# A change to a kernel

A Trainium2 kernel in Tile. Each change is traced through the code before it is run; then its result is given, and at the end why.

## The inputs

From the reference program:

~~~python
D_MODEL = 1024
BATCH = 1
SEQ = 256
DEPTH = 1
GRID_W = 64
CTX_LEN = 256
RET_HEADS = 8
RET_QK_DIM = 64
RET_V_DIM = 128
RET_QK_WIDTH = RET_HEADS * RET_QK_DIM
RET_V_WIDTH = RET_HEADS * RET_V_DIM
CHUNK = 128
ROPE_BASE = 10000.0
FOURIER_GROUPS = 4
FOURIER_GROUP_DIM = 128
FOURIER_WIDTH = FOURIER_GROUPS * FOURIER_GROUP_DIM
Q_OFF = 0
K_OFF = Q_OFF + RET_QK_WIDTH
V_OFF = K_OFF + RET_QK_WIDTH
G_OFF = V_OFF + RET_V_WIDTH
F_OFF = G_OFF + RET_V_WIDTH
IN_COLS = F_OFF + FOURIER_WIDTH
N_BRANCHES = 2
FFN_DIM = 2816
CONV_W = 3
N_MOD = 6
EPS = 1e-6
CHUNK_2 = 64
RMS_EPS = 1e-6
RW_HEADS = 8
RW_HEAD_DIM = 64
RW_WIDTH = RW_HEADS * RW_HEAD_DIM
RW_DECAY_LORA = 64
RW_AAA_LORA = 64
RW_GATE_LORA = 128
RW_GN_EPS = 64e-5
ML_HEADS = 4
ML_HEAD_DIM = 128
ML_WIDTH = ML_HEADS * ML_HEAD_DIM
ML_CONV = 4
ML_NORM_EPS = 1e-5
N_BRANCH = 2
PEER_HEADS = 8
PEER_KEYS = 128
PEER_EXPERTS = PEER_KEYS * PEER_KEYS
PEER_QDIM = 256
PEER_HALF = PEER_QDIM // 2
PEER_TOPK = 16
def setup_inputs(seed=0):
    out = dict(first_inputs(seed))
    for name, value in second_inputs(seed + 1).items():
        if name != "x":
            out[name + "_2"] = value
    return out
def setup_inputs(seed=0):
    import zlib
    import numpy as np
    out = dict(_drawn_inputs(seed))
    spreads = {}
    factors = {'b_mod': 2.731,
     'b_branch_gate': 36.556,
     'conv_b': 6.423,
     'norm1_g_2': 2.767,
     'rw_a0_2': 3.164,
     'rw_k_k_2': 64.0,
     'rw_k_a_2': 4.749,
     'rw_gn_w_2': 41.584,
     'rw_gn_b_2': 41.92,
     'ml_conv_q_b_2': 59.304,
     'ml_conv_k_b_2': 63.312,
     'ml_b_i_2': 64.0,
     'ml_norm_w_2': 39.84,
     'gate_b_2': 7.488,
     'norm2_g_2': 25.536,
     'final_g_2': 7.718}
    for name, (base, spread) in spreads.items():
        noise = np.random.default_rng([zlib.crc32(name.encode()), seed]).standard_normal(out[name].shape)
        drawn = base * np.exp(spread * noise) if base else spread * noise
        out[name] = __import__('jax').numpy.asarray(drawn.astype(out[name].dtype))
    for name, factor in factors.items():
        out[name] = (out[name] * factor).astype(out[name].dtype)
    return out
~~~

## The kernel

This version passes the check below. Parts that the changes do not touch are left out, as marked.

~~~python
import math
from contextlib import ExitStack
import numpy as np
import concourse.bass as bass
import concourse.tile as tile
from concourse import mybir
from concourse._compat import with_exitstack
F32 = mybir.dt.float32
F32R = mybir.dt.float32r
BF16 = mybir.dt.bfloat16
U32 = mybir.dt.uint32
AF = mybir.ActivationFunctionType
ALU = mybir.AluOpType
AX = mybir.AxisListType
PSUM = bass.MemoryType.PSUM
P = 128
T = 256
D = 1024
KT = D // P
NB = T // P
RH = 8
FFN = 2816
NUP = 11
TOPK = 16
PH = 8
START = "ssssmqmfmqmxnlnnn" + "f" + "hssss" + "c" + "qfqfqf"
NUPS = (11, 11, 11, 11)
BESIDE = (("v", 1), ("o", 1), ("q", 1), ("k", 2), ("g0", 2), ("g1", 2), ("g2", 1), ("g3", 1))
EPS = 1e-6
def _blob(parts):
    cols, off, arrs = {}, 0, []
    for name, a in parts:
        a = np.asarray(a, np.float32)
        full = np.zeros((P, int(np.prod(a.shape[1:]))), np.float32)
        full[: a.shape[0]] = a.reshape(a.shape[0], -1)
        cols[name] = (off, a.shape)
        off += full.shape[1]
        arrs.append(full)
    return np.ascontiguousarray(np.concatenate(arrs, axis=1)), cols
def _consts1():
    p = np.arange(P)
    t = np.arange(T)
    inv = (np.float32(10000.0) ** (-np.arange(16, dtype=np.float32) / np.float32(16))).astype(np.float32)
    row = (t // 64).astype(np.float32)
    col = (t % 64).astype(np.float32)
    ang = np.concatenate([row[:, None] * inv, col[:, None] * inv], axis=-1).astype(np.float32)
    cos = np.cos(ang).astype(np.float32).T[p % 32]
    sin = np.sin(ang).astype(np.float32).T[p % 32]
    rot = np.zeros((P, P), np.float32)
    for m in range(P):
        if m % 64 < 32:
            rot[m + 32, m] = -1.0
        else:
            rot[m - 32, m] = 1.0
    al = 2 * np.pi * np.outer(t, t) / T
    dl = np.concatenate([np.cos(al)[:, :129], np.sin(al)[:, 1:128]], axis=1) / 16.0
    ad = 2 * np.pi * np.outer(p, p) / P
    dd = np.concatenate([np.cos(ad), -np.sin(ad), np.sin(ad)], axis=1) / math.sqrt(P)
    global _DFT
    _DFT = np.ascontiguousarray(np.concatenate([dl[:P], dl[P:], dd], axis=1).astype(np.float32))
    c = np.arange(384)[None, :] - 128 - p[:, None]
    return [
        ("rot", rot), ("cos", cos), ("sin", sin),
        ("toepa", np.maximum(c, 0)), ("toepb", np.maximum(-c, 0)),
        ("ip1", np.tile(t + 1, (P, 1))), ("rev", np.tile(T - t, (P, 1))),
    ]
def _consts2():
    p = np.arange(P)
    t = np.arange(T)
    same = (p[:, None] // 64) == (p[None, :] // 64)
# ... lines 71 to 88 left out
    return [
# ... lines 90 to 94 left out
        ("reset", np.tile((t % 64 != 0), (P, 1))),
        ("causal", p[:, None] <= p[None, :]),
    ]
def _cols(v):
    return np.asarray(v).reshape(-1, P).T
# ... lines 100 to 112 left out
def _vec2(i):
    g = lambda n: i[n + "_2"][0]
    parts = [
        ("n1g", _cols(g("norm1_g"))), ("mu", _cols(g("rw_mu"))), ("w0", _cols(g("rw_w0"))),
        ("a0", _cols(g("rw_a0"))), ("kk", _cols(g("rw_k_k"))), ("ka", _cols(g("rw_k_a"))),
        ("rk", _cols(g("rw_r_k").reshape(-1))), ("gnw", _cols(g("rw_gn_w"))), ("gnb", _cols(g("rw_gn_b"))),
        ("cqw", np.stack([_cols(g("ml_conv_q_w")[j]) for j in range(4)], axis=1)), ("cqb", _cols(g("ml_conv_q_b"))),
        ("ckw", np.stack([_cols(g("ml_conv_k_w")[j]) for j in range(4)], axis=1)), ("ckb", _cols(g("ml_conv_k_b"))),
        ("mnw", _cols(g("ml_norm_w"))), ("gb", _cols(g("gate_b"))), ("n2g", _cols(g("norm2_g"))),
        ("bi", g("ml_b_i").reshape(4, 1)), ("bf", g("ml_b_f").reshape(4, 1)),
    ]
    return parts
def _chunks(w, width=512):
    k, n = w.shape
    return np.ascontiguousarray(w.reshape(k // P, P, n // width, width).transpose(2, 1, 0, 3))
def _layout(i):
# ... lines 129 to 132 left out
    io = np.ascontiguousarray(np.stack([np.eye(P), np.ones((P, P)), np.ones((P, P)), np.tile(np.arange(P), (P, 1))], axis=1).astype(np.float32))
# ... lines 134 to 157 left out
    return a, (v1c, k1c), v2c
def pulls(work, n):
    def f():
        for _ in range(n):
            next(work, None)
    return f
class _Slots:
    def __init__(self, pool, classes):
        self.pool = pool
        self.classes = sorted(classes)
        self.free_ = {c: [f"s{c}_{i}" for i in range(n)] for c, n in classes}
        self.at = {}
    def __call__(self, shape, name, dt=F32):
        n = int(np.prod(shape[1:])) * 4
        c = next(c for c, _ in self.classes if c >= n)
        tag = self.free_[c].pop(0)
        t = self.pool.tile(shape, dt, tag=tag, name=name)
        self.at[name] = (c, tag)
        return t
    def free(self, *names):
        for n in names:
            c, tag = self.at.pop(n)
            self.free_[c].append(tag)
class _Builder:
    def __init__(self, tc, a, v1c, v2c, out, dbg):
        self.tc, self.nc, self.a, self.out, self.dbg = tc, tc.nc, a, out, dbg
        self.v1c, self.v2c = v1c, v2c
        self.busy = False
        self.ahead = []
    def dump(self, name, ap):
        if self.dbg is not None and name in self.dbg:
            self.nc.sync.dma_start(self.dbg[name], ap)
    def ps(self, name, dt=F32):
        return self.pp.tile([P, 512], dt, tag="b", name=name, bufs=4)
    def psd(self, name):
        return self.pp.tile([P, 512], F32, tag="d", name=name, bufs=4)
    def tmp(self, shape, name, dt=F32):
        n = int(np.prod(shape[1:]))
        tag, bufs = next(x[1:] for x in ((64, "t0", 8), (256, "t1", 6), (512, "t2", 4)) if x[0] >= n)
        return self.tp.tile(shape, dt, tag=tag, name=name, bufs=bufs)
    def split(self, src, h, l):
        self.nc.scalar.copy(h, src)
        self.nc.vector.tensor_sub(l, src, h.bitcast(F32))
    def weights(self, src, n=512, kts=2):
        nc = self.nc
        w = kts * n
        v = lambda t: t[:, :w].rearrange("p (k n) -> p k n", k=kts)
        wf = v(self.wp.tile([P, 1024], F32, tag="wf", name="wf", bufs=4))
        wh = v(self.wp.tile([P, 1024], F32R, tag="wh", name="wh", bufs=3))
        wl = v(self.wp.tile([P, 1024], F32R, tag="wl", name="wl", bufs=3))
        nc.sync.dma_start(wf, src)
        self.split(wf, wh, wl)
        return wh, wl
    def mm_b(self, ps, w, xs, k0, kts, c0, start, stop, n=P):
        nc, (xh, xl), (wh, wl) = self.nc, xs, w
        for k in range(kts):
            s, e = start and k == 0, stop and k == kts - 1
            p, q = wh[:, k, c0:c0 + n], wl[:, k, c0:c0 + n]
            nc.tensor.matmul(ps, p, xh[:, k0 + k, :], start=s, stop=False, skip_group_check=True)
            nc.tensor.matmul(ps, p, xl[:, k0 + k, :], start=False, stop=False, skip_group_check=True)
            nc.tensor.matmul(ps, q, xh[:, k0 + k, :], start=False, stop=e, skip_group_check=True)
    def mm_a(self, ps, w, xs, k0, kts, b, n, start, stop):
        nc, (xh, xl), (wh, wl) = self.nc, xs, w
        for k in range(kts):
            s, e = start and k == 0, stop and k == kts - 1
            x, y = xh[:, k0 + k, b * P:(b + 1) * P], xl[:, k0 + k, b * P:(b + 1) * P]
            nc.tensor.matmul(ps, x, wh[:, k, :n], start=s, stop=False)
            nc.tensor.matmul(ps, x, wl[:, k, :n], start=False, stop=False)
            nc.tensor.matmul(ps, y, wh[:, k, :n], start=False, stop=e)
    def lin(self, src, kts, n, bs=(), as_=(), beside=None):
        for _ in self.lin_units(src, kts, n, bs, as_, beside):
            pass
    def lin_units(self, src, kts, n, bs=(), as_=(), beside=None):
        pb = [[self.psd("psb").rearrange("p (a t) -> p a t", a=2) for _ in range(n // 256)] for _ in bs]
        pa = [[self.psd("psa") for _ in range(NB)] for _ in as_]
        st = min(1024 // n, kts)
        for k0 in range(0, kts, st):
            w = self.ahead.pop(0) if self.ahead else self.weights(src[:, k0:k0 + st], n, st)
            if beside is not None:
                beside()
            s, e = k0 == 0, k0 + st == kts
            for (x, _), pl in zip(bs, pb):
                for i in range(n // P):
                    self.mm_b(pl[i // 2][:, i % 2], w, x, k0, st, i * P, s and i % 2 == 0, e)
            for (x, _), pl in zip(as_, pa):
                for b in range(NB):
                    self.mm_a(pl[b][:, :n], w, x, k0, st, b, n, s, e)
            yield
        for (_, f), pl in zip(bs, pb):
            for i, ps in enumerate(pl):
                f(ps, 2 * i)
        for (_, f), pl in zip(as_, pa):
            for b, ps in enumerate(pl):
                f(ps[:, :n], b)
    def squares(self, xt, w=None, last=0, warm=False):
        nc = self.nc
        self.pss = self.ps("pss") if self.busy else self.psd("pss")
        for k in range(KT):
# ... lines 256 to 262 left out
            if k >= last:
                nc.tensor.matmul(self.pss[:, :T], self.ones, sq, start=k == last, stop=k == KT - 1)
            yield
    def rstd(self, xt, w=None, eps=None, sums=None):
        nc = self.nc
        if sums is None:
            sums = self.squares(xt, w, warm=w is not None)
        for _ in sums:
            pass
        ps = self.pss
        r = self.tmp([P, T], "rstd")
        nc.scalar.activation(r, ps[:, :T], AF.Sqrt, bias=self.eps if eps is None else eps, scale=1.0 / D)
        nc.vector.reciprocal(r, r)
        return r
    def norming(self, xt, r, mul, add, h, l):
        nc = self.nc
        for k in range(KT):
            t = self.tmp([P, T], "nt")
            nc.vector.scalar_tensor_tensor(t, xt[:, k], mul[:, k:k + 1], r, op0=ALU.mult, op1=ALU.mult)
            if add is None:
                self.split(t, h[:, k], l[:, k])
            else:
                s = add[:, k:k + 1]
                nc.scalar.activation(h[:, k], t, AF.Identity, bias=s)
                nc.vector.scalar_tensor_tensor(l[:, k], t, s, h[:, k].bitcast(F32), op0=ALU.add, op1=ALU.subtract)
            yield
    def normed(self, xt, r, mul, add):
        h, l = (self.hp.tile([P, KT, T], F32R, tag=i, name="hx" + i) for i in "hl")
        return (h, l), self.norming(xt, r, mul, add, h, l)
    def blob(self, src, cols, name, tag, width, queue=None):
        t = self.cp.tile([P, width], F32, tag=tag, name=name)
        (queue or self.nc.sync).dma_start(t[:, :src.shape[1]], src)
        def get(n):
            o, shp = cols[n]
            w = int(np.prod(shp[1:]))
            ap = t[:shp[0], o:o + w]
            if len(shp) == 3:
                ap = ap.rearrange("p (a b) -> p a b", a=shp[1])
            return ap
        return get
    def rope(self, dst, scale):
        nc = self.nc
        def consume(ps, n0):
            s = self.tmp([P, 2, T], "rs")
            nc.scalar.activation(s, ps, AF.Copy, scale=scale)
            pr = self.ps("psr").rearrange("p (a t) -> p a t", a=2)
            for i in range(2):
                nc.tensor.matmul(pr[:, i], self.C1("rot"), s[:, i], start=True, stop=True)
            u = self.tmp([P, 2, T], "ru")
            nc.vector.tensor_mul(u, pr, self.C1("sin")[:, None, :].to_broadcast([P, 2, T]))
            d = dst[:, n0:n0 + 2]
            nc.vector.tensor_mul(d, s, self.C1("cos")[:, None, :].to_broadcast([P, 2, T]))
            nc.vector.tensor_add(d, d, u)
        return consume
    def block1(self, xt):
        nc, tc, a, S = self.nc, self.tc, self.a, self.S
        V = self.V1
        xct = S([P, KT, T], "xct")
        ident, ones = self.ident, self.ones
        cp = self.cp
        cs = cp.tile([P, KT, 2], F32, name="cs")
        nc.scalar.activation(cs, V("cv"), AF.Silu)
        mod = cp.tile([P, 48], F32, name="mod")
        modc = cp.tile([P, 16], F32, name="modc")
        def mod_load(j, k0):
            wf = self.wp.tile([P, 1024], F32, tag="wf", name="wf", bufs=4).rearrange("p (k n) -> p k n", k=2)
            nc.sync.dma_start(wf, a["wmod"][j][:, k0:k0 + 2])
            return wf
        csh = cp.tile([P, KT, 2], F32R, name="csh")
        csl = cp.tile([P, KT, 2], F32R, name="csl")
# ... lines 333 to 377 left out
        m1 = cp.tile([P, 2, KT], F32, name="m1")
        def scales(j):
            js = slice(4 * j, 4 * j + 4)
            for i, m in enumerate((mod, modc)):
                nc.vector.scalar_tensor_tensor(m1[:, i, js], m[:, 8 + 4 * j:12 + 4 * j], 1.0, V("n1w")[:, js], op0=ALU.add, op1=ALU.mult)
# ... lines 383 to 385 left out
        lgp = cp.tile([P, 2, 4], F32, name="lgp")
        lgr = cp.tile([P, 2, 8], F32, name="lgr")
        for i, (p, d) in enumerate((("dfp", "dfr"), ("dbp", "dbr"))):
            nc.scalar.activation(lgp[:, i], V(p), AF.Exp)
            nc.scalar.activation(lgr[:, i], V(d), AF.Exp)
# ... lines 391 to 393 left out
        wctx = cp.tile([P, 2, 2, 8], F32, name="wctx")
# ... lines 395 to 398 left out
        self.fc = fc = cp.tile([P, KT], F32, name="fc")
        nc.vector.tensor_mul(fc, V("fnw"), V("fnw"))
        nc.scalar.activation(fc, fc, AF.Sqrt, bias=self.eps)
        pulls(first, 3)()
        nc.sync.dma_start(xt, a["xt"])
        r = self.rstd(xt)
        first = mod_first(2)
        pulls(first, 4)()
        scales(0)
        hc = tuple(S([P, KT, T], "hc" + i, F32R) for i in "hl")
        hx, soon = self.normed(xt, r, m1[:, 0], mod[:, 0:8])
        qt = S([P, 4, T], "qt")
        f = S([P, 2, 512], "f")
        def fcopy(ps, b):
            nc.scalar.copy(f[:, b], ps)
        gq = self.lin_units(a["win"][0], KT, 512, bs=[(hx, self.rope(qt, 0.125))])
        gf = self.lin_units(a["win"][6], KT, 512, as_=[(hx, fcopy)])
        second = mod_first(1), mod_first(3)
        work = {"s": soon, "m": second[0], "n": second[1], "q": gq, "f": gf}
        for i in START:
            if i == "x":
# ... lines 420 to 428 left out
            else:
                next(work[i], None)
        late = self.norming(xct, rc, m1[:, 1], modc[:, 0:8], *hc)
        kt = S([P, 4, T], "kt")
        kw = S([P, 2, 2, 512], "kw")
        def kctx(ps, b):
            ps = ps.rearrange("p (h d) -> p h d", h=8)
            for i in range(2):
                nc.vector.tensor_mul(kw[:, i, b].rearrange("p (h d) -> p h d", h=8), ps,
                                     wctx[:, i, b, :, None].to_broadcast([P, 8, 64]))
        units = iter(range(1000))
        def beside():
            n = next(units)
            if n < 12 or n % 2 == 0:
                next(rest, None)
        self.lin(a["win"][1], KT, 512, bs=[(hx, self.rope(kt, 1.0))], as_=[(hc, kctx)], beside=pulls(late, 2))
        S.free("xct")
        v = S([P, 2, D], "v")
        vc = S([P, 2, D], "vc")
        for j in range(2):
            def copy_to(dst, j=j):
                def f(ps, b):
                    nc.scalar.copy(dst[:, b, j * 512:(j + 1) * 512], ps)
                return f
            self.lin(a["win"][2 + j], KT, 512, as_=[(hc, copy_to(vc)), (hx, copy_to(v))], beside=beside)
        S.free("hch", "hcl")
        st = S([P, 2, 4, P], "st")
        for i in range(2):
# ... lines 457 to 461 left out
            nc.scalar.copy(st[:, i], ps)
        next(rest)
        S.free("kw", "vc")
        self.dump("qt", qt)
        self.dump("kt", kt)
        self.dump("st", st)
        stat = cp.tile([P, 2, RH, 2], F32, name="stat")
        o = S([P, 2, D], "o")
        for h in range(RH):
            rows = slice(64 * (h % 2), 64 * (h % 2) + 64)
            if h % 2 == 0:
                qd = self.tmp([P, 2, T], "qd")
                for i, n in enumerate(("ip1", "rev")):
                    nc.scalar.activation(qd[:, i], C(n), AF.Exp, scale=lgp[:, i, h // 2:h // 2 + 1])
                    nc.vector.tensor_mul(qd[:, i], qd[:, i], qt[:, h // 2])
# ... lines 477 to 479 left out
            nc.scalar.activation(e, e, AF.Exp)
            nc.vector.tensor_add(e[:, 128:256], e[:, 128:256], ident)
            ps = self.ps("pssc").rearrange("p (a t) -> p a t", a=2)
            pt = self.tmp([P, 2, T], "pt")
# ... lines 484 to 493 left out
            for b in range(2):
                bs = self.tmp([P, 6], "bs")
                nc.vector.bn_stats(bs, po[:, b * P:(b + 1) * P])
                nc.vector.bn_aggr(stat[:, b, h], bs)
            nc.scalar.copy(o[:, :, h * P:(h + 1) * P], po[:, :256].rearrange("p (b e) -> p b e", b=2))
        self.dump("o", o)
        gs = S([P, 2, D], "gs")
        for j in range(2):
            def silu(ps, b, j=j):
                nc.scalar.activation(gs[:, b, j * 512:(j + 1) * 512], ps, AF.Silu)
            self.lin(a["win"][4 + j], KT, 512, as_=[(hx, silu)], beside=beside)
        gr = S([P, KT, T], "gr")
        gf = S([P, KT, T], "gf")
        for j in range(4):
            def gates(ps, n0, j=j):
                for i in range(2):
                    n = 4 * j + n0 + i
                    nc.scalar.activation((gr if n < 8 else gf)[:, n % 8], ps[:, i], AF.Sigmoid, bias=V("bbg")[:, n:n + 1])
            self.lin(a["wbg"][j], KT, 512, bs=[(hx, gates)], beside=beside)
        foh = S([P, 4, T], "foh", F32R)
        fol = S([P, 4, T], "fol", F32R)
# ... lines 515 to 518 left out
        for g in range(4):
# ... lines 520 to 526 left out
            pz = self.ps("psz")
            for i, (w, x) in enumerate(((0, s[:, 0, :129]), (0, s[:, 1, :127]), (1, s[:, 0, 129:]), (2, s[:, 1, 127:254]))):
                o0, o1 = ((0, 129), (129, 256), (1, 128), (129, 256))[i]
                nc.tensor.matmul(pz[:, o0:o1], dd[:, w], x, start=i == 0, stop=i > 1, skip_group_check=True)
            self.split(pz[:, :T], foh[:, g], fol[:, g])
        S.free("f")
        S.free("v", "kt", "qt", "st")
        rs = cp.tile([P, 2, RH], F32, name="rs8")
        nc.scalar.activation(rs, stat[:, :, :, 1], AF.Sqrt, bias=self.eps)
        nc.vector.reciprocal(rs, rs)
        for b in range(2):
            for h in range(RH):
                hs = slice(h * P, (h + 1) * P)
                nc.vector.tensor_scalar(o[:, b, hs], o[:, b, hs], stat[:, b, h, 0:1], rs[:, b, h:h + 1],
                                        op0=ALU.subtract, op1=ALU.mult)
            nc.vector.tensor_mul(o[:, b], o[:, b], gs[:, b])
        roh, rol = (self.hp.tile([P, KT, T], F32R, tag=i, name="ro" + i) for i in "hl")
        for b in range(2):
            for q in range(2):
                pt = self.ps("pstr").rearrange("p (a t) -> p a t", a=4)
                for i in range(4):
                    nc.tensor.transpose(pt[:, i], o[:, b, (4 * q + i) * P:(4 * q + i + 1) * P], ident)
                self.split(pt, roh[:, 4 * q:4 * q + 4, b * P:(b + 1) * P], rol[:, 4 * q:4 * q + 4, b * P:(b + 1) * P])
        S.free("gs", "o")
        mh, ml = self.merge(beside, gr, gf, (a["wro"], KT, (roh, rol)), (a["wfo"], 4, (foh, fol)))
        S.free("foh", "fol", "gr", "gf")
        sums = self.squares(xt, last=3, warm=True)
        def half():
            yield beside()
            yield beside()
            for _ in range(2):
                for _ in range(2):
                    next(sums)
                yield beside()
        half = pulls(half(), 1)
        for j in range(2):
            def yout(ps, n0, j=j):
                for i in range(2):
                    n = 4 * j + n0 + i
                    nc.vector.scalar_tensor_tensor(xt[:, n], ps[:, i], mod[:, 16 + n:17 + n], xt[:, n], op0=ALU.mult, op1=ALU.add)
            self.lin(a["wo"][j], KT, 512, bs=[((mh, ml), yout)], beside=half if j else beside)
        S.free("mh", "ml")
        self.dump("x1", xt)
        for _ in rest:
            pass
        m2 = cp.tile([P, KT], F32, name="m2")
        nc.vector.scalar_tensor_tensor(m2, mod[:, 32:40], 1.0, V("n2w"), op0=ALU.add, op1=ALU.mult)
        r = self.rstd(xt, sums=sums)
        h2, soon = self.normed(xt, r, m2, mod[:, 24:32])
        cw, cb = V("cw"), V("cb")
        acc = [self.ps("acc").rearrange("p (a t) -> p a t", a=2) for _ in range(4)]
        def down(j, fh, fl):
            for k in range(2):
                w = self.weights(a["wdn"][j][:, k:k + 1], D, 1)
                for n in range(8):
                    self.mm_b(acc[n // 2][:, n % 2], w, (fh[:, k:k + 1], fl[:, k:k + 1]), 0, 1, n * P,
                              j == 0 and k == 0 and n % 2 == 0, j == NUP - 1 and k == 1)
            S.free("fh%d" % j, "fl%d" % j)
        late = []
        for j in range(NUP):
            act = {}
            def conv(ps, n0, j=j):
                cv = self.tmp([P, 2, T], "cv")
                for i in range(2):
                    n = (0 if n0 == 0 else 22) + 2 * j + i
                    nc.scalar.activation(cv[:, i], ps[:, i], AF.Identity, bias=cb[:, n:n + 1], scale=cw[:, 1, n:n + 1])
                    nc.vector.scalar_tensor_tensor(cv[:, i, 1:], ps[:, i, :T - 1], cw[:, 0, n:n + 1], cv[:, i, 1:], op0=ALU.mult, op1=ALU.add)
                    nc.vector.scalar_tensor_tensor(cv[:, i, :T - 1], ps[:, i, 1:], cw[:, 2, n:n + 1], cv[:, i, :T - 1], op0=ALU.mult, op1=ALU.add)
                act[n0] = cv
            self.lin(a["wup"][j], KT, 512, bs=[(h2, conv)], beside=None if j else pulls(soon, 2))
            nc.scalar.activation(act[0], act[0], AF.Gelu_apprx_tanh)
            nc.vector.tensor_mul(act[0], act[0], act[2])
# ... lines 599 to 609 left out
        self.dump("x2", xt)
    def merge(self, beside, gr, gf, one, two):
        nc, S = self.nc, self.S
        for j in range(2):
            def first(ps, n0, j=j):
                n = 4 * j + n0
                nc.vector.tensor_mul(gf[:, n:n + 2], ps, gf[:, n:n + 2])
            self.lin(two[0][j], two[1], 512, bs=[(two[2], first)], beside=beside)
        x = one[2]() if callable(one[2]) else one[2]
        mh = S([P, KT, T], "mh", F32R)
        ml = S([P, KT, T], "ml", F32R)
        for j in range(2):
            def second(ps, n0, j=j):
                n = 4 * j + n0
                nc.vector.tensor_mul(gr[:, n:n + 2], ps, gr[:, n:n + 2])
                nc.vector.tensor_add(gr[:, n:n + 2], gr[:, n:n + 2], gf[:, n:n + 2])
                self.split(gr[:, n:n + 2], mh[:, n:n + 2], ml[:, n:n + 2])
            self.lin(one[0][j], one[1], 512, bs=[(x, second)], beside=beside)
        return mh, ml
    def block2(self, xt, C, V):
        nc, tc, a, S = self.nc, self.tc, self.a, self.S
        gp, f = self.cp, self.V1("fnw")
        fn = gp.tile([P, KT], F32, name="fn")
        nc.vector.tensor_mul(fn, f, V("n1g"))
        hx, soon = self.normed(xt, self.rstd(xt, self.fc, self.eps2), fn, None)
        r = self.rstd(xt)
        pre = {}
        def early():
            for n in ("mq", "mk", "og"):
                pre[n] = S([P, 4, T], n)
            for n in ("gr", "gf"):
                pre[n] = S([P, KT, T], n)
        self.early, self.pre, self.yr = early, pre, None
        chain = self.chain(hx, soon, xt, r, C, V)
        next(chain)
        va = self.va = self.cp.tile([P, 2, 4, P + 1], F32, name="va")
        nc.vector.memset(va[:, :, :, P:], 1.0)
        gr, gf = pre["gr"], pre["gf"]
        def vcopy(ps, b):
            nc.scalar.copy(va[:, b, :, :P], ps.rearrange("p (h d) -> p h d", h=4))
        def osig(ps, n0):
            nc.scalar.activation(pre["og"][:, n0:n0 + 2], ps, AF.Sigmoid)
        def gates(j):
            def f(ps, n0):
                for i in range(2):
                    n = 4 * j + n0 + i
                    nc.scalar.activation((gr if n < 8 else gf)[:, n % 8], ps[:, i], AF.Sigmoid, bias=V("gb")[:, n:n + 1])
            return f
        lins = {
            "q": (a["wml"][0], [(hx, self.ml_conv(pre["mq"], "cqw", "cqb", None, V))], []),
            "k": (a["wml"][1], [(hx, self.ml_conv(pre["mk"], "ckw", "ckb", P ** -0.5, V))], []),
            "v": (a["wml"][2], [], [(hx, vcopy)]),
            "o": (a["wml"][3], [(hx, osig)], []),
        }
        for j in range(4):
            lins["g%d" % j] = (a["wg2"][j], [(hx, gates(j))], [])
        def mixing(which):
            for n, m in which:
                w, bs, as_ = lins[n]
                self.lin(w, KT, 512, bs=bs, as_=as_, beside=pulls(chain, m))
        mixing(BESIDE[:6])
        while self.yr is None:
            next(chain)
        def last():
            mixing(BESIDE[6:])
            for _ in chain:
                pass
            return self.ym
        mh, ml = self.merge(pulls(chain, 1), gf, gr, (a["pml"], 4, last), (a["prw"], 4, self.yr))
        S.free("yrh", "yrl", "ymh", "yml", "gr", "gf")
        sums = self.squares(xt, last=3, warm=True)
        half = iter([None] * 2 + [sums] * 2)
        def squares():
            s = next(half)
            if s is not None:
                next(s)
                next(s)
        for j in range(2):
            def yout(ps, n0, j=j):
                n = 4 * j + n0
                nc.vector.tensor_add(xt[:, n:n + 2], ps, xt[:, n:n + 2])
            self.lin(a["wo2"][j], KT, 512, bs=[((mh, ml), yout)], beside=squares if j else None)
        self.sums = sums
        S.free("mh", "ml")
        self.dump("x4", xt)
    def chain(self, hx, soon, xt, r, C, V):
        yield from self.rwkv(hx, soon, xt, r, C, V)
        yield from self.mlstm(C, V)
    def rwkv(self, hx, soon, xt, r, C, V):
        nc, tc, a, S = self.nc, self.tc, self.a, self.S
        ident, rp = self.ident, self.cp
        omu = rp.tile([P, 14], F32, name="omu")
        nc.vector.tensor_scalar(omu, V("mu"), -1.0, 1.0, op0=ALU.mult, op1=ALU.add)
        def shift(dst, m0):
            def consume(ps, n0):
                for i in range(2):
                    d, m = dst[:, n0 + i], m0 + n0 + i
                    nc.scalar.activation(d, ps[:, i], AF.Copy, scale=omu[:, m:m + 1])
                    nc.vector.scalar_tensor_tensor(d[:, 1:], ps[:, i, :T - 1], V("mu")[:, m:m + 1], d[:, 1:], op0=ALU.mult, op1=ALU.add)
            return consume
        zl = self.tmp([P, 2, T], "zl")
        self.lin(a["wlo"][0], KT, 256, bs=[(hx, shift(zl, 12))], beside=pulls(soon, 4))
        self.early()
        zk = S([P, 4, T], "zk")
        self.lin(a["wrw"][1], KT, 512, bs=[(hx, shift(zk, 4))])
        for k in range(KT):
            nc.vector.scalar_tensor_tensor(xt[:, k], xt[:, k], self.V1("fnw")[:, k:k + 1], r, op0=ALU.mult, op1=ALU.mult)
        self.dump("x3", xt)
        zr = S([P, 4, T], "zr")
        zv = S([P, 4, T], "zv")
        z = {}
        first = self.rwkv_first(zl, zk, z, C, V)
        self.lin(a["wrw"][0], KT, 512, bs=[(hx, shift(zr, 0))], beside=pulls(first, 1))
        self.lin(a["wrw"][2], KT, 512, bs=[(hx, shift(zv, 8))], beside=pulls(first, 1))
        for _ in first:
            pass
        lw, at, gt, kk, nr = (z[n] for n in ("lw", "at", "gt", "kk", "nr"))
        self.ml_gates(hx, C, V)
        yield
        kr = S([P, 4, 2, 2, P], "kr")
        bt = S([P, 4, T], "bt")
        bon = S([P, 4, T], "bon")
        oka = rp.tile([P, 4], F32, name="oka")
        nc.vector.tensor_scalar(oka, V("ka"), -1.0, 1.0, op0=ALU.mult, op1=ALU.add)
        pend = rp.tile([P, 4, 4], F32, name="pend")
        sp = lambda x: x.rearrange("p (b t) -> p b t", b=2)
        for n in range(4):
            c = math.exp(-0.5)
            cl = self.tmp([P, T], "cl")
            nc.vector.tensor_tensor_scan(cl, C("reset"), lw[:, n], 0.0, op0=ALU.mult, op1=ALU.add)
# ... lines 740 to 760 left out
            nc.vector.tensor_mul(zk[:, n], zk[:, n], cl)
            yield
        S.free("lw", "at", "kkn", "zr")
        rm = C("rwmask").rearrange("p a t -> p (a t)")
        zs = [self.cp.tile([P, 4, 64], F32, name="zs%d" % i) for i in range(4)]
        nc.vector.memset(zs[0], 0.0)
        yt = S([P, 4, T], "yt")
        for b in range(2):
            bs = slice(b * P, (b + 1) * P)
            tm = {}
            for name, src in (("b", bt), ("k", zk), ("v", zv), ("q", None)):
                d = S([P, 4, P], "tm" + name)
                ps = self.ps("pstm").rearrange("p (a t) -> p a t", a=4)
                for n in range(4):
                    nc.tensor.transpose(ps[:, n], kr[:, n, b, 0] if src is None else src[:, n, bs], ident)
                nc.scalar.copy(d, ps)
                tm[name] = d.rearrange("p n d -> p (n d)")
            yield
            mts = [S([P, 4, 4, P], "mt%d" % i) for i in range(2)]
            mt = lambda h, i: mts[h // 4][:, h % 4, i]
            rt = S([P, RH, P], "rt")
            tt = S([P, RH, P], "tt")
            for h in range(RH):
# ... lines 784 to 790 left out
                if h % 4 == 3:
                    yield
            def turn():
                for g in range(2):
                    ps = self.ps("pstt").rearrange("p (a t) -> p a t", a=4)
                    for y in range(4):
                        nc.tensor.transpose(ps[:, y], rt[:, 4 * g + y], ident)
                    nc.scalar.copy(tt[:, 4 * g:4 * g + 4], ps)
            idb = ident[:, None, :].to_broadcast([P, 4, P])
            for g in range(2):
                ys = slice(4 * g, 4 * g + 4)
                nc.vector.tensor_mul(rt[:, ys], mts[g][:, :, 0], C("lev1t")[:, None, :].to_broadcast([P, 4, P]))
                nc.vector.tensor_sub(rt[:, ys], idb, rt[:, ys])
            turn()
            yield
            for lv in range(1, 6):
                for g in range(2):
# ... lines 808 to 817 left out
                if lv < 5:
                    turn()
                yield
            ktt = S([P, 4, P], "ktt")
            u = S([P, 512], "u")
# ... lines 823 to 835 left out
            nc.scalar.activation(uv, pu, AF.Copy, scale=-1.0)
            yield
            for half in range(2):
                ch = 2 * b + half
# ... lines 840 to 850 left out
                if ch < 3:
# ... lines 852 to 859 left out
                    nc.vector.tensor_mul(z, z, pend[:, :, ch:ch + 1].to_broadcast([P, 4, 64]))
                yield
            ps = self.ps("psy").rearrange("p (n t) -> p n t", n=4)
            for h in range(RH):
# ... lines 864 to 871 left out
            nc.scalar.copy(yt[:, :, bs], ps)
            S.free("tmb", "tmk", "tmv", "tmq", "mt0", "mt1", "rt", "tt", "ktt", "u", "uv")
        S.free("kr", "bt", "zk", "zv")
        yrh = S([P, 4, T], "yrh", F32R)
        yrl = S([P, 4, T], "yrl", F32R)
        for n in range(4):
# ... lines 878 to 892 left out
            self.split(y, yrh[:, n], yrl[:, n])
            yield
        self.dump("yrw", yt)
        S.free("yt", "bon", "grw")
        self.yr = yrh, yrl
    def rwkv_first(self, zl, zk, z, C, V):
        nc, a, S = self.nc, self.a, self.S
        lora = self.wp.tile([P, 1024], F32, tag="wf", name="lora", bufs=4)
# ... lines 901 to 906 left out
        for n in range(4):
# ... lines 908 to 917 left out
            if n % 2:
                yield
        kk = S([P, 4, T], "kkn")
        pn = self.ps("psn")
        for n in range(4):
# ... lines 923 to 925 left out
            nc.tensor.matmul(pn[:8, :T], C("hs")[:, n], sq, start=n == 0, stop=n == 3)
        yield
        nr = self.cp.tile([8, T], F32, name="nr")
        nc.scalar.activation(nr, pn[:8, :T], AF.Sqrt)
        nc.vector.tensor_scalar(nr, nr, 1e-12, None, op0=ALU.max)
        nc.vector.reciprocal(nr, nr)
        z.update(lw=lw, at=at, gt=gt, kk=kk, nr=nr)
        yield
    def ml_gates(self, hx, C, V):
        nc, a = self.nc, self.a
        ident, mp = self.ident, self.cp
        ps = self.ps("psi")
        self.mm_b(ps[:8, :T], self.weights(a["wif"][0], 8, KT), hx, 0, KT, 0, True, True, 8)
        zi = self.tmp([8, T], "zi")
        nc.scalar.copy(zi, ps[:8, :T])
        pf = self.ps("psfg")
        nc.tensor.matmul(pf[:4, :T], C("fsel"), zi, start=True, stop=True)
        fg = self.tmp([4, T], "fgate")
        nc.vector.tensor_scalar(fg, pf[:4, :T], V("bf"), None, op0=ALU.add)
        ea = self.tmp([4, T], "ea")
        nc.scalar.activation(ea, fg, AF.Abs)
        nc.scalar.activation(ea, ea, AF.Exp, scale=-1.0)
        nc.scalar.activation(ea, ea, AF.Ln, bias=1.0)
        nc.vector.scalar_tensor_tensor(fg, fg, 0.0, ea, op0=ALU.min, op1=ALU.subtract)
        bc = self.tmp([4, T], "bc")
        nc.vector.tensor_tensor_scan(bc, self.onesrow[:4], fg, 0.0, op0=ALU.mult, op1=ALU.add)
        gr = self.tmp([4, T], "grr")
        nc.vector.scalar_tensor_tensor(gr, zi[:4], V("bi"), bc, op0=ALU.add, op1=ALU.subtract)
        rho = mp.tile([4, T], F32, name="rho")
        nc.vector.tensor_tensor_scan(rho, self.onesrow[:4], gr, 0.0, op0=ALU.mult, op1=ALU.max)
        mm = self.tmp([4, T], "mm")
        nc.vector.tensor_add(mm, bc, rho)
        gc = mp.tile([P, 2, 2, 4], F32, name="gc")
        ps = self.ps("psgc").rearrange("p (a c) -> p a c", c=4)
        for i, s in enumerate((gr, mm)):
            for b in range(2):
                nc.tensor.transpose(ps[:, 2 * i + b, :], s[:, b * P:(b + 1) * P], ident[:4, :4])
        nc.vector.tensor_copy(gc.rearrange("p a b c -> p (a b) c"), ps[:, :4])
        nc.scalar.activation(gc[:, 1], gc[:, 1], AF.Exp, scale=-1.0)
        self.rho, self.gc = rho, gc
    def ml_conv(self, dst, w, bias, scale, V):
        nc = self.nc
        def consume(ps, n0):
            for i in range(2):
                n = n0 + i
                d = dst[:, n]
                nc.scalar.activation(d, ps[:, i], AF.Identity, bias=V(bias)[:, n:n + 1], scale=V(w)[:, 3, n:n + 1])
                for j in range(3):
                    o = 3 - j
                    nc.vector.scalar_tensor_tensor(d[:, o:], ps[:, i, :T - o], V(w)[:, j, n:n + 1], d[:, o:], op0=ALU.mult, op1=ALU.add)
            d = dst[:, n0:n0 + 2]
            nc.scalar.activation(d, d, AF.Silu)
            if scale is not None:
                nc.vector.tensor_scalar(d, d, scale, None, op0=ALU.mult)
        return consume
    def mlstm(self, C, V):
        nc, tc, a, S = self.nc, self.tc, self.a, self.S
        ident, mp = self.ident, self.cp
        qt, kt, og, va, rho, gc = self.pre["mq"], self.pre["mk"], self.pre["og"], self.va, self.rho, self.gc
        num = S([P, 2, 4, P], "num")
        ymh = S([P, 4, T], "ymh", F32R)
        yml = S([P, 4, T], "yml", F32R)
        den = mp.tile([P, 2, 4], F32, name="den")
        vr = mp.tile([P, 2, 4], F32, name="vr")
        stat = mp.tile([P, 2, 4, 2], F32, name="mstat")
        for h in range(4):
            pr = self.ps("psrho")
            nc.tensor.matmul(pr[:, :T], C("sel4")[:, h], rho, start=True, stop=True)
            pts = []
            for s in range(2):
                t0 = s * P
                n = T - t0
                e = self.tmp([P, T], "me")
                nc.vector.tensor_scalar(e[:, :n], pr[:, t0:T], gc[:, 0, s, h:h + 1], 0.0, op0=ALU.subtract, op1=ALU.max)
                nc.scalar.activation(e[:, :n], e[:, :n], AF.Exp, scale=-1.0)
                nc.vector.tensor_mul(e[:, :P], e[:, :P], C("causal"))
                ps = self.ps("psms")
                nc.tensor.matmul(ps[:, :n], kt[:, h, t0:t0 + P], qt[:, h, t0:], start=True, stop=True)
                pt = self.tmp([P, T], "mpt")
                nc.vector.tensor_mul(pt[:, :n], ps[:, :n], e[:, :n])
                pts.append(pt)
            for b in range(2):
                po = self.ps("psmo")
                for s in range(b + 1):
                    nc.tensor.matmul(po[:, :P + 1], pts[s][:, (b - s) * P:(b - s) * P + P], va[:, s, h, :], start=s == 0, stop=s == b)
                nc.scalar.activation(den[:, b, h:h + 1], po[:, P:P + 1], AF.Abs)
                bs = self.tmp([P, 6], "mbs")
                nc.vector.bn_stats(bs, po[:, :P])
                nc.vector.bn_aggr(stat[:, b, h], bs)
                nc.scalar.copy(num[:, b, h], po[:, :P])
            yield
            if h % 2 == 0:
                continue
            hs = slice(h - 1, h + 1)
            d, r = den[:, :, hs], vr[:, :, hs]
            nc.vector.tensor_max(d, d, gc[:, 1, :, hs])
            nc.vector.reciprocal(d, d)
            nc.vector.tensor_mul(r, stat[:, :, hs, 1], d)
            nc.vector.tensor_mul(r, r, d)
            nc.scalar.activation(r, r, AF.Sqrt, bias=self.eps_ml)
            nc.vector.reciprocal(r, r)
            nc.vector.tensor_mul(r, r, d)
            for g in (h - 1, h):
                for b in range(2):
                    nc.vector.tensor_scalar(num[:, b, g], num[:, b, g], stat[:, b, g, 0:1], vr[:, b, g:g + 1], op0=ALU.subtract, op1=ALU.mult)
                ps = self.ps("pstm2")
                for b in range(2):
                    nc.tensor.transpose(ps[:, b * P:(b + 1) * P], num[:, b, g], ident)
                nc.vector.scalar_tensor_tensor(og[:, g], ps[:, :T], V("mnw")[:, g:g + 1], og[:, g], op0=ALU.mult, op1=ALU.mult)
                self.split(og[:, g], ymh[:, g], yml[:, g])
            yield
        S.free("mq", "mk", "num")
        self.dump("yml", og)
        S.free("og")
        self.ym = ymh, yml
    def residual(self, xt):
        nc = self.nc
        self.acc = [[self.ps("acc") for _ in range(2)] for _ in range(NB)]
        for b in range(NB):
            for k in range(KT):
                nc.tensor.matmul(self.acc[b][k // 4][:, k % 4 * P:(k % 4 + 1) * P], xt[:, k, b * P:(b + 1) * P], self.ident,
                                 start=k % 4 == 0, stop=False, skip_group_check=True)
    def k2(self, shape, name, dt=F32):
        return self.kp.tile(shape, dt, tag="k", name=name, bufs=6)
    def ksm(self, shape, name, dt=F32):
        return self.kp.tile(shape, dt, tag="m", name=name, bufs=8)
    def topk(self, s, b, j):
        nc = self.nc
        neg = -3.0e38
        def best(v, i, x):
            nc.vector.max(v[:, 0:8], x)
            nc.vector.max_index(i[:, 0:8], v[:, 0:8], x)
            nc.vector.match_replace(x, v[:, 0:8], x, neg)
            nc.vector.max(v[:, 8:16], x)
            nc.vector.max_index(i[:, 8:16], v[:, 8:16], x)
        sv = self.ksm([P, 4, TOPK], "sv")
        si = self.ksm([P, 4, TOPK], "si", U32)
        for i in range(4):
            best(sv[:, i], si[:, i], s[:, i])
            if i % 2:
                yield
        sf = self.ksm([P, 4, TOPK], "sf")
        nc.vector.tensor_copy(sf, si)
        cd = self.k2([P, 2, TOPK, TOPK], "cd")
        bv = self.ksm([P, 2, TOPK], "bv")
        bp = self.ksm([P, 2, TOPK], "bp", U32)
        for h in range(2):
            nc.vector.tensor_add(cd[:, h], sv[:, 2 * h, :, None].to_broadcast([P, TOPK, TOPK]),
                                 sv[:, 2 * h + 1, None, :].to_broadcast([P, TOPK, TOPK]))
            best(bv[:, h], bp[:, h], cd[:, h].rearrange("p a b -> p (a b)"))
            yield
        pos = self.ksm([P, 2, 2, TOPK], "pos", U32)
        nc.vector.tensor_scalar(pos[:, 0], bp, 4, None, op0=ALU.logical_shift_right)
        nc.vector.tensor_scalar(pos[:, 1], bp, 15, None, op0=ALU.bitwise_and)
        pf = self.ksm([P, 2, 2, TOPK], "pf")
        nc.vector.tensor_copy(pf, pos)
        for w in range(2):
# ... lines 1083 to 1087 left out
            nc.vector.tensor_reduce(self.pick[b][:, w, 2 * j:2 * j + 2], oh, axis=AX.X, op=ALU.add)
            yield
        mx = self.ksm([P, 2], "mx")
        nc.vector.tensor_copy(mx, bv[:, :, 0])
# ... lines 1092 to 1096 left out
        nc.vector.tensor_mul(self.pick[b][:, 2, 2 * j:2 * j + 2], bv, sm[:, :, None].to_broadcast([P, 2, TOPK]))
        yield
    def experts(self, th, tl):
        nc, a, kp = self.nc, self.a, self.kp
        ident, iota = self.ident, self.iota
        W = self.bp.tile([P, P, T], F32, name="W")
        self.pick = [kp.tile([P, 3, PH, TOPK], F32, tag="pick", name="pick%d" % b, bufs=3) for b in range(NB)]
# ... lines 1104 to 1107 left out
        def settle(keep=0):
            while len(late) > keep:
                late.pop(0)()
        def put(ps):
            n, t0 = self.n, 4 * self.m
            if t0 < T:
                nc.scalar.activation(W[:, n:n + 2, t0:], ps[:, :, t0:], AF.Gelu)
            if t0:
                g = self.k2([P, 2, T], "g")[:, :, :t0]
                nc.scalar.activation(g, ps[:, :, :t0], AF.Gelu)
                nc.vector.tensor_mul(W[:, n:n + 2, :t0], W[:, n:n + 2, :t0], g)
            self.n += 2
# ... lines 1120 to 1132 left out
        def onehot(m):
            p = pt[4 * m // P]
            ts = slice(4 * m % P, 4 * m % P + 4)
            q1 = self.k2([P, 4, P], "q1")
            q2 = self.k2([P, 4, P], "q2")
            for i in range(4):
                t = 4 * m % P + i
                nc.vector.tensor_scalar(q1[:, i], iota, p[:, 0, t:t + 1], p[:, 2, t:t + 1], op0=ALU.is_equal, op1=ALU.mult)
            nc.vector.tensor_tensor(q2, iota[:, None, :].to_broadcast([P, 4, P]), p[:, 1, ts, None].to_broadcast([P, 4, P]), op=ALU.is_equal)
            return q1, q2
        def gates(q1, q2):
            ps = self.psd("psg").rearrange("p (a t) -> p a t", a=4)
            for i in range(4):
                nc.tensor.matmul(ps[:, i], q2[:, i], q1[:, i], start=True, stop=True)
            def put():
                n, t0 = self.n, 4 * self.m
                v = W[:, :, t0:t0 + 4].rearrange("p i t -> p t i")
                if n:
                    nc.vector.tensor_mul(v[:, :, :n], ps[:, :, :n], v[:, :, :n])
                if n < P:
                    nc.scalar.copy(v[:, :, n:], ps[:, :, n:])
                self.m += 1
            return put
        todo = []
        def beside():
            while todo:
                if next(todo[0], 0) is None:
                    return
                todo.pop(0)
        for j in range(4):
            def cq(ps, n0):
                nc.scalar.copy(q[n0 // 2], ps)
            q = [self.k2([P, 2, T], "pq") for _ in range(2)]
            self.lin(a["wq"][j], KT, 512, bs=[((th, tl), cq)], beside=beside)
            while todo:
                beside()
            up()
            sk = self.wp.tile([P, 1024], F32, tag="wf", name="sk", bufs=4)[:, :512].rearrange("p (a t) -> p a t", a=4)
# ... lines 1171 to 1178 left out
            for i in range(1, NUPS[j]):
                up(beside if i % 4 != 3 else None)
        while todo:
            up(beside)
        pt = []
        for b in range(NB):
            ps = self.psd("pspt").rearrange("p (a t) -> p a t", a=4)
            for i in range(3):
                nc.tensor.transpose(ps[:, i], self.pick[b][:, i].rearrange("p h k -> p (h k)"), ident)
            pt.append(kp.tile([P, 3, P], F32, tag="pick", name="pickt%d" % b, bufs=3))
            nc.scalar.copy(pt[b], ps[:, :3])
        G = T // 4
# ... lines 1191 to 1195 left out
            def step(m=m):
                nonlocal q
                r, q = q, onehot(m + 1) if m + 1 < G else None
                settle()
                late.append(gates(*r))
# ... lines 1201 to 1206 left out
        def out(n, b, w, wv):
            (wh, wl), (vh, vl) = w, wv
            x, y = (z[:, n % 2, b * P:(b + 1) * P] for z in (wh, wl))
            for c in range(2):
                cs = slice(c * 512, (c + 1) * 512)
                nc.tensor.matmul(acc[b][c], x, vh[:, 0, cs], start=False, stop=False, skip_group_check=True)
                nc.tensor.matmul(acc[b][c], x, vl[:, 0, cs], start=False, stop=False, skip_group_check=True)
                nc.tensor.matmul(acc[b][c], y, vh[:, 0, cs], start=False, stop=n == P - 1, skip_group_check=True)
# ... lines 1215 to 1224 left out
        fg = self.wp.tile([P, 1024], F32, tag="wf", name="fg", bufs=4)
        nc.sync.dma_start(fg, a["fg"].to_broadcast([P, D]))
        for b in range(NB):
# ... lines 1228 to 1245 left out
            nc.vector.scalar_tensor_tensor(o[1], acc[b][1], r, f[1], op0=ALU.mult, op1=ALU.mult)
            for c, q in enumerate((nc.scalar if b else nc.sync, nc.sync)):
                q.dma_start(self.out[0, b * P:(b + 1) * P, c * 512:(c + 1) * 512], o[c])
@with_exitstack
def tile_blocks(ctx, tc, a, v1c, v2c, out, dbg=None):
    nc = tc.nc
    k = _Builder(tc, a, v1c, v2c, out, dbg)
    gp = k.gp = ctx.enter_context(tc.tile_pool(name="g", bufs=1))
    k.hp = ctx.enter_context(tc.tile_pool(name="h", bufs=1))
    k.wp = ctx.enter_context(tc.tile_pool(name="wp", bufs=1))
    k.pp = ctx.enter_context(tc.tile_pool(name="pp", bufs=1, space=PSUM))
    for n, v in (("eps", EPS), ("eps_gn", 64e-5), ("eps_ml", 1e-5), ("eps2", EPS * EPS)):
        t = gp.tile([P, 1], F32, name=n)
        nc.vector.memset(t, v)
        setattr(k, n, t)
    io = gp.tile([P, 4, P], F32, name="io")
    k.consts = lambda: nc.sync.dma_start(io, a["io"])
    k.ident, k.ones, k.onesrow = io[:, 0], io[:, 1], io[:, 1:3].rearrange("p a t -> p (a t)")
    k.iota = io[:, 3]
    k.warm = gp.tile([P, 1], F32, name="warm")
    with ExitStack() as c0:
        k.cp = c0.enter_context(tc.tile_pool(name="cb", bufs=1))
        k.S = _Slots(c0.enter_context(tc.tile_pool(name="s", bufs=1)), [(2048, 7), (4096, 12), (8192, 6)])
        k.tp = c0.enter_context(tc.tile_pool(name="t", bufs=1))
# ... lines 1270 to 1272 left out
        xt = k.S([P, KT, T], "xt")
        k.block1(xt)
        C = V = k.blob(a["cv2"], v2c, "cv2", "blob", wid, nc.gpsimd)
# ... lines 1276 to 1279 left out
        for i in range(3):
            k.ahead.append(k.weights(a["wq"][0][:, 2 * i:2 * i + 2]))
            pulls(work, 2 if i < 2 else KT)()
    with ExitStack() as c1:
        k.bp = c1.enter_context(tc.tile_pool(name="w", bufs=1))
        k.kp = c1.enter_context(tc.tile_pool(name="k", bufs=1))
        k.experts(th, tl)
def kernel(**inputs):
    import concourse.bacc as _bacc
    from concourse.bass_utils import run_bass_kernel_spmd as _run
    nc = _bacc.Bacc("TRN2", target_bir_lowering=False, num_devices=1)
    arrays, v1c, v2c = _layout(inputs)
    aps = {n: nc.dram_tensor(f"in_{n}_dram", v.shape, mybir.dt.from_np(v.dtype), kind="ExternalInput").ap()
           for n, v in arrays.items()}
    out = nc.dram_tensor("out_0_dram", (1, T, D), F32, kind="ExternalOutput").ap()
    with tile.TileContext(nc) as tc:
        tile_blocks(tc, aps, v1c, v2c, out)
    r = _run(nc, [{f"in_{n}_dram": v for n, v in arrays.items()}], core_ids=[0])
    return r.results[0]["out_0_dram"]
~~~

## The check

Each version is built for the chip and then run in the instruction-level simulator with its race detector on. The run must end, and the outputs must be finite and agree with the reference within bounds. A version can fail by a data race, a semaphore race, a deadlock, NaN or inf, wrong values, a read of memory that it has not written, or a refusal by the build. The simulator fills memory that was never written with NaN and refuses most reads of bytes that still belong to an earlier tile. Tile gives a tile its slot at its first write; tiles of one tag take their slots in the order in which the code first writes them, while other ready work may be reordered; a deadlock over slots is found when the kernel is built.

## Change 1, to the kernel above

~~~diff
--- before.py
+++ after.py
@@ -25,7 +25,7 @@
 PH = 8
 START = "ssssmqmfmqmxnlnnn" + "f" + "hssss" + "c" + "qfqfqf"
 NUPS = (11, 11, 11, 11)
-BESIDE = (("v", 1), ("o", 1), ("q", 1), ("k", 2), ("g0", 2), ("g1", 2), ("g2", 1), ("g3", 1))
+BESIDE = (("q", 1), ("k", 1), ("v", 1), ("g0", 2), ("g1", 2), ("o", 1), ("g2", 1), ("g3", 1))
 EPS = 1e-6
 def _blob(parts):
     cols, off, arrs = {}, 0, []
@@ -667,11 +667,11 @@
             for n, m in which:
                 w, bs, as_ = lins[n]
                 self.lin(w, KT, 512, bs=bs, as_=as_, beside=pulls(chain, m))
-        mixing(BESIDE[:6])
+        mixing(BESIDE[:5])
         while self.yr is None:
             next(chain)
         def last():
-            mixing(BESIDE[6:])
+            mixing(BESIDE[5:])
             for _ in chain:
                 pass
             return self.ym
~~~

### Trace

1. The diff, hunk by hunk.
 - Hunk 1 reorders `BESIDE` to q1, k1, v1, g0 2, g1 2, o1, g2 1, g3 1. It changes when the `"q"`, `"k"`, `"v"`, `"o"` lins write `pre["mq"]`, `pre["mk"]`, `va` and `pre["og"]`, and drops k's pulls from 2 to 1.
 - Hunk 2 changes `mixing(BESIDE[:6])` to `[:5]`, so q, k, v, g0, g1 run before the `yr` loop.
 - Hunk 3 changes `mixing(BESIDE[6:])` to `[5:]`, so o, g2, g3 run inside `last()`.

2. Is every lin still run once? `[:5]` and `[5:]` partition the eight entries, so each one runs exactly once. Names, shapes and operands are unchanged.

3. Pulls made by the first `mixing`. `lin_units` uses `st = min(1024 // n, kts)` = 2 for n = 512, so KT = 8 gives 4 units, and `beside()` is called once per unit. After the change: q 4, k 4, v 4, g0 8, g1 8 = 28. Before it: v 4, o 4, q 4, k 8, g0 8, g1 8 = 36.

4. Yields of `rwkv` after the one that the first `next(chain)` reaches.
 - The `for n in range(4)` loop gives 4.
 - Each b gives 1 after the transposes, 2 from `h % 4 == 3`, 1 after `turn()`, 5 over lv, 1 after `uv`, and 2 from the halves, which is 12. Two b give 24.
 - The last loop over n gives 4. The printed total is 32.
 - Pull 33 therefore sets `self.yr = yrh, yrl`, leaves `rwkv`, and runs on through `yield from self.mlstm` to that generator's first yield, after head 0. Some lines inside these loops are left out; the argument below needs only that `yr` is unset until `rwkv` ends.

5. Do the first mLSTM heads have their inputs? Head 0 reads `kt[:, h, ...]`, `qt[:, h, ...]` and `va[:, s, h, :]`. The lins q, k, v finish at pulls 4, 8 and 12, and their consumers (`ml_conv`, `vcopy`) run at the end of each lin. All of that precedes pull 33, so these reads are covered, as is the ones column by `nc.vector.memset(va[:, :, :, P:], 1.0)`.

6. Are the merge gates ready? The call is `self.merge(pulls(chain, 1), gf, gr, ...)`, so the parameter `gf` is the tile `gr`, filled by g0 and g1, both before the merge. The parameter `gr` is the tile `gf`, filled by g2 and g3 inside `last()`, which runs at `x = one[2]()` before `second`. Both close.

7. Who writes `og` before `mlstm` reads it? The only printed producer is `osig`: `nc.scalar.activation(pre["og"][:, n0:n0 + 2], ps, AF.Sigmoid)`. `early()` only makes the tile with `S([P, 4, T], n)`. `osig` is a consumer of lin o, which now runs as the first entry in `last()`.

8. Pulls between `yr` and `last()`. After 28 pulls, `while self.yr is None` goes on until pull 33, with head 0 done. `merge` first runs its two `first` lins with `two[1]` = 4: st = 2, so 2 units each, 4 pulls in all.
 - First lin, unit 1: pull 34 does head 1 and stops at the yield after it.
 - First lin, unit 2: pull 35 resumes past `if h % 2 == 0: continue` with h = 1 and issues, for g = 0 and 1, `scalar_tensor_tensor(og[:, g], ps[:, :T], V("mnw")[:, g:g + 1], og[:, g], ...)`.
 - Second lin: pulls 36 and 37 do heads 2 and 3.
 `last()` starts only after these.

9. Does anything put `osig` ahead of pull 35? In the old order o's consumer ran after 8 pulls, far ahead of the same read at pull 35. Now it comes at the end of lin o, after its four pulls 38 to 41. Tile's dependencies follow the traced order, so it cannot move a later write before an earlier read to supply it. At pull 35 the read operand `og[:, 0]` has no writer. Its slot, of the 4096-byte class, holds either fill or an earlier tile's bytes.

10. Heads 2 and 3: pull 38, in o's first unit, reads `og[:, 2]` and `og[:, 3]`, also unwritten. Pull 39 frees `og` and sets `self.ym`. `osig` then writes a tile already consumed. This is the same fault continued.

11. Could a slot deadlock come first? The slots asked of `S` are the same, and `mh` and `ml` are of the 8192 class, so the freed 4096-byte tags of `og`, `mq` and `mk` are not taken before `osig`'s late write. The printed lines show no cycle.

12. Weighing: the read of `og` ahead of its only writer is certain on every schedule, and it is met as a read of unwritten or earlier bytes before any NaN or wrong value reaches an output. The forecast is a failure by such a read.

Verdict before the run: it reads memory that it has not written, or goes out of bounds (chance of passing: 3 in 100).

### Result

The version read memory that it had not written, or went out of bounds.

~~~text
RuntimeError: Attempt to read data for sbuf tensor og_5484 (id: 713) accessed memory that's uninitialized
~~~

## Trying a fix

Steps 8 and 9 found this: `og_5484` is the tile `pre["og"]`, read by the `scalar_tensor_tensor` at pull 35 before lin o's `osig` wrote it. The 5/3 split set it off; moving the split to six keeps the new `BESIDE` order and counts.

~~~diff
--- before.py
+++ after.py
@@ -668,9 +668,9 @@
                 w, bs, as_ = lins[n]
                 self.lin(w, KT, 512, bs=bs, as_=as_, beside=pulls(chain, m))
-        mixing(BESIDE[:5])
+        mixing(BESIDE[:6])
         while self.yr is None:
             next(chain)
         def last():
-            mixing(BESIDE[5:])
+            mixing(BESIDE[6:])
             for _ in chain:
                 pass
~~~

Lin o now takes pulls 29 to 32, and `osig` writes all four columns of `og` at its end, before the read at pull 35. Lins q, k and v still finish by pull 12; g2 and g3 stay in `last()` before `second`. The slots asked of `S` are unchanged. The remaining risk is a yield or use of `og` in the left-out lines, where lin o now runs only one pull ahead of `yr`; that is unlikely. Chance of passing: 94 in 100.

The patched version passed the check.

The run confirms that lin o inside the first `mixing` call removes the read of unwritten bytes, and no other fault showed; it was not run on a chip. It is a cure, and adds no order beyond the dependency that the read needs: `osig` now writes `og` ahead of its reader. It gives up the change's 5/3 split, so only g2 and g3 stay in `last()`. The patch takes back the whole second printed hunk, so the passing version is the original kernel with the new `BESIDE` alone.

## Why change 1 failed

A dependency follows the order in which the code writes instructions, so a read, here the one in an in-place multiply, needs its operand's producer traced first, whatever room the schedule leaves. The original kernel was protected by `"o"` standing second within `BESIDE[:6]`, so its consumer was traced after 8 pulls. By the code, a chip would multiply by whatever the slot held and split that into `ymh` and `yml`: harm, not run.

The trace in hindsight. The forecast was right, by the true cause; steps 7 to 9 decided it and hold. The pull counts, 28 and 36, recompute. Step 1 numbers three hunks where the diff prints two, the second of which holds both slice changes; that slip touches nothing later. Step 9 left open whether the slot holds fill or an earlier tile's bytes; the message settles it as uninitialized. It names no instruction, so the read of `og[:, 0]` is likely the one. Step 4's total of 32 yields rests partly on left-out lines, and the passing run does not test it exactly. Step 10's reads at pull 38 are the same fault, absent from the patched version. On step 11, the failing run shows that the build finished without a slot deadlock.

To carry over. When a producer is moved later beside a generator that is pulled forward unit by unit, count the pulls up to the first read of each tile it fills, and include the pulls made by the caller before the moved code starts.
